# A change to a kernel

A Trainium2 kernel in raw Bass. Each change is traced through the code before it is run; then its result is given, and at the end why.

## The inputs

From the reference program:

~~~python
D_MODEL = 2048
BATCH = 1
SEQ = 256
DEPTH = 2
CHUNK = 64
Q_BLOCK = 128
HEAD_DIM = 128
N_HEADS = D_MODEL // HEAD_DIM
H_SB = N_HEADS // 3
H_FOX = N_HEADS // 3
H_DIFF = N_HEADS - H_SB - H_FOX
MIX_WIDTH = N_HEADS * HEAD_DIM
DIFF_HALF = HEAD_DIM // 2
N_IN = 3 * MIX_WIDTH + H_FOX
N_EXPERTS = 16
N_GROUPS = 4
EXPERTS_PER_GROUP = N_EXPERTS // N_GROUPS
TOP_K = 2
D_EXPERT = D_MODEL // 4
EPS = 1e-6
kernel_name = 'hybrid_diff_sb_fox_groupmoe_trunk'
_drawn_inputs = setup_inputs
def setup_inputs(seed: int = 0) -> dict:
    key = jax.random.key(seed)
    ks = jax.random.split(key, 24)
    f32 = jnp.float32
    nrm = lambda k, shape, sc: jax.random.normal(k, shape, f32) * sc
    gain = lambda k, shape: 1.0 + 0.02 * jax.random.normal(k, shape, f32)
    res_scale = (2.0 * DEPTH) ** -0.5
    return {
        'x': jax.random.normal(ks[0], (BATCH, SEQ, D_MODEL), f32),
        'attn_norm': gain(ks[1], (DEPTH, D_MODEL)),
        'w_in': nrm(ks[2], (DEPTH, D_MODEL, N_IN), D_MODEL ** -0.5),
        'b_forget': jax.random.uniform(ks[3], (DEPTH, H_FOX), f32, 1.0, 6.0),
        'qnorm_diff': gain(ks[4], (DEPTH, DIFF_HALF)),
        'knorm_diff': gain(ks[5], (DEPTH, DIFF_HALF)),
        'lam_q1': nrm(ks[6], (DEPTH, DIFF_HALF), 0.1),
        'lam_k1': nrm(ks[7], (DEPTH, DIFF_HALF), 0.1),
        'lam_q2': nrm(ks[8], (DEPTH, DIFF_HALF), 0.1),
        'lam_k2': nrm(ks[9], (DEPTH, DIFF_HALF), 0.1),
        'subln_diff': gain(ks[10], (DEPTH, HEAD_DIM)),
        'onorm_sb': gain(ks[11], (DEPTH, HEAD_DIM)),
        'qnorm_fox': gain(ks[12], (DEPTH, HEAD_DIM)),
        'knorm_fox': gain(ks[13], (DEPTH, HEAD_DIM)),
        'onorm_fox': gain(ks[14], (DEPTH, HEAD_DIM)),
        'w_out': nrm(ks[15], (DEPTH, MIX_WIDTH, D_MODEL), MIX_WIDTH ** -0.5 * res_scale),
        'ffn_norm': gain(ks[16], (DEPTH, D_MODEL)),
        'w_router': nrm(ks[17], (D_MODEL, N_EXPERTS), D_MODEL ** -0.5),
        'router_bias': nrm(ks[18], (N_EXPERTS,), 0.01),
        'w_gate': nrm(ks[19], (DEPTH, N_EXPERTS, D_MODEL, D_EXPERT), D_MODEL ** -0.5),
        'w_up': nrm(ks[20], (DEPTH, N_EXPERTS, D_MODEL, D_EXPERT), D_MODEL ** -0.5),
        'w_down': nrm(ks[21], (DEPTH, N_EXPERTS, D_EXPERT, D_MODEL), D_EXPERT ** -0.5 * res_scale),
    }
def setup_inputs(seed=0):
    import zlib
    import numpy as np
    out = dict(_drawn_inputs(seed))
    spreads = {}
    factors = {}
    for name, (base, spread) in spreads.items():
        noise = np.random.default_rng([zlib.crc32(name.encode()), seed]).standard_normal(out[name].shape)
        drawn = base * np.exp(spread * noise) if base else spread * noise
        out[name] = jnp.asarray(drawn.astype(out[name].dtype))
    for name, factor in factors.items():
        out[name] = (out[name] * factor).astype(out[name].dtype)
    return out
~~~

## The kernel

This version passes the check below. Parts that the changes do not touch are left out, as marked.

~~~python
from contextlib import ExitStack, contextmanager
import numpy as np
import concourse.bass as bass
from concourse import mybir
F32 = mybir.dt.float32
F32R = mybir.dt.float32r
I32 = mybir.dt.int32
U32 = mybir.dt.uint32
ALU = mybir.AluOpType
ACT = mybir.ActivationFunctionType
AX = mybir.AxisListType.X
P = 128
D, SEQ, DEPTH = 2048, 256, 2
NT = SEQ // P
NC = D // P
# ... lines 16 to 21 left out
NE, NG, F = 16, 4, D // 4
EG = NE // NG
EPS = 1e-6
SLOTS = P // 2
# ... lines 26 to 29 left out
UNIT = 4 * COLS
HALF = UNIT // 2
PART = 2 * D * F // (P * UNIT)
# ... lines 33 to 39 left out
DEEP_CUT = 6
# ... lines 41 to 62 left out
SMALL = _at
CN = {}
_at = 0
for _name, _n in (("ident", P), ("gains", DEPTH * 2 * NC), ("before", P), ("ones", P), ("before2", P), ("upto", P), ("after", P),
# ... lines 67 to 79 left out
def steps_at(after, late=None):
# ... lines 81 to 85 left out
        at.setdefault(n, []).append(i)
    return at
SCORE = steps_at(1)
SOFT = steps_at(2)
EXPS = steps_at(3)
WEIGH = steps_at(4)
MIDDLE = steps_at({"a": 5, "b": 6, "c": 5})
BACK = steps_at({"a": 6, "b": 8, "c": 6})
SUMMED = steps_at(7)
STICK = steps_at(9)
OUTPUT = steps_at({"a": 6, "b": 9, "c": 6}, 0)
OUT = steps_at({"a": 7, "b": 10, "c": 7}, 1)
# ... lines 98 to 108 stand in the diff
GATE_OUT = {"first": GATED_AT["first"] + DEEP_CUT, "mid": GATED_AT["mid"] + DEEP_CUT, "last": GATED_AT["last"] + 4}
GATE_SIGMOID = {"first": GATE_OUT["first"] + 1, "mid": GATE_OUT["mid"] + 2, "last": GATE_OUT["last"] + 2}
GATE_SILU = {"first": GATE_OUT["first"] + 2, "mid": GATE_OUT["mid"] + 4, "last": GATE_OUT["last"] + 2}
GATE_TURN = {"first": GATED_AT["first"] + 2, "mid": GATED_AT["mid"] + 2, "last": GATE_OUT["last"] - 1}
UP_OUT = DEEP_CUT - 1
UP_TURN = 1
UP_DONE = PLAN["last"].rindex("u")
LAST_UP_OUT = UP_DONE + 2
LAST_UP_TURN = UP_DONE + 1
LAST_GATED = UP_DONE + 3
LAST_ACT = UP_DONE + 5
LAST = NE - 2
END_BANK = (0, 1, 6, 7)
JOIN_BANK = (4, 2, 0, 6)
STORE = {PLAN["mid"].rindex("d") + DEEP_CUT - 3 * PART + k: n for n, k in enumerate((0, 1, 3, 5))}
def part_slot(h, kind):
    return (h if kind == "first" else h + 2 * PART) % DEEP_CUT
# ... lines 126 to 137 left out
    put("after", i > j)
    q = np.concatenate([np.broadcast_to(i, (P, P)), np.broadcast_to(i + P, (P, SEQ))], 1)
    k = np.concatenate([np.arange(P), np.arange(SEQ)])[None, :]
    put("ndist", np.where(k // 64 <= q // 64, -np.abs(q - k), -BIG))
    put("causal", np.where(j <= i, 0.0, -BIG))
    put("slot", np.arange(SLOTS)[None, :])
    put("fold", i % SLOTS == np.arange(SLOTS)[None, :])
    put("token", np.arange(P)[:, None] + P * np.arange(NT)[None, :] + 1)
    put("gcode", np.tile(NG - np.arange(NG), NT)[None, :])
    put("ecode", np.tile(NE - np.arange(NE), NT)[None, :])
    return t
FIXED = {
# ... lines 150 to 156 stand in the diff
    "qk_banked": (NH, 0), "qkT_ready": (NH, 0), "s_banked": (NH, 0), "z_ready": (HB, 0),
    "soft_ready": (HB, 0), "keep_ready": (HB, 0), "sum_ready": (HB, 0), "a_ready": (HB, 0),
    "aT_ready": (HB, 0), "neg_max": (HA + HC, 0), "exps_ready": (HA + HC, 0), "weights_ready": (HA, 0),
    "sums_ready": (HC, 0), "m_banked": (NH, 0), "wT_ready": (HA + HC, 0), "o_banked": (NH, 0),
    "o_ready": (NH, 0), "mix_scaled": (NH // 2, 0), "r_banked": (1, 0), "r_summed": (1, 0),
    "r_exp": (1, 0), "mask_ready": (1, 0),
    "rank_banked": (1, 0), "block_out": (NBLOCKS, 0), "cut_free": (2 * (IN_UNITS + OUT_UNITS), 2 * NE * EXP_UNITS + DEEP_CUT - CUT),
    "again_ready": (0, 1), "again_read": (0, 4), "chosen_ready": (0, 3), "slot_banked": (0, 2),
    "tables_ready": (0, 2),
}
class Tally:
    def __init__(self, e, sems, start=None, counted=()):
        self.e, self.sems = e, sems
        self.start = start or {}
        self.layer = 0
# ... lines 172 to 177 left out
    def due(self, k, n=1):
        e = self.e
        self.n[k] = self.n.get(k, 0) + n
        if k in self.reg:
            if k not in self.base:
                self.base[k] = e.snap(self.reg[k])
            value = self.base[k] + self.n[k]
        else:
            a, b = FIXED[k]
            value = self.start.get(k, 0) + self.n[k] + self.layer * a
            if b:
                if "rounds" not in self.base:
                    self.base["rounds"] = e.snap(self.rounds)
                value = value + self.base["rounds"] * b
        return value
    def fence(self):
        self.e.sem_inc(self.sems["fence"], 1)
    def by(self, k, n):
        return self.due(k, n - self.n.get(k, 0))
    def ahead(self, k, n):
        value = self.due(k, n)
        self.n[k] -= n
        return value
# ... lines 201 to 207 left out
    def loop(self, cm):
        self.fence()
# ... lines 210 to 217 left out
    def layers(self):
        for layer in range(DEPTH):
            self.layer = layer
            yield layer
# ... lines 222 to 225 left out
        self.layer = 0
    def decide(self):
        e = self.e
        e.wait_ge(self.sems["again_ready"], self.due("again_ready"))
        self.fence()
        e.reg_add(self.limit, self.limit, e.value_load(self.again, min_val=0, max_val=1))
        if self.tells:
            e.sem_inc(self.sems["again_read"], 1)
    @contextmanager
    def one_round(self):
        e = self.e
        self.fence()
# ... lines 238 to 247 left out
def trunk(nc, x_in, in_units, forget_w, out_units, expert_units, norms, small_in, const_in, router_in,
          rows_dram, picks_dram, out):
    with ExitStack() as ctx:
# ... lines 251 to 254 left out
        bank = [ctx.enter_context(nc.psum_tensor(f"bank{i}", [P, COLS], F32)) for i in range(8)]
        x = sb("x", [P, NT, D])
        xh = sb("xh", [P, NC, SEQ], F32R)
        xl = sb("xl", [P, NC, SEQ], F32R)
        proj = sb("proj", [P, NT, WIN])
        rows = sb("rows", [P, NT, D])
# ... lines 261 to 265 left out
        small = sb("small", [P, SMALL])
# ... lines 267 to 269 left out
        fc = sb("fc", [P, NC, 2 * FPAD], F32R)
        fcr = sb("fcr", [P, NC, FPAD])
        rt = sb("rt", [P, NC, 2 * NE], F32R)
# ... lines 273 to 279 left out
        gains = sb("gains", [P, 2, NC])
# ... lines 281 to 301 left out
        def sml(name):
            return small[:, SM[name][0]:SM[name][1]]
        ident, after, upto = cst("ident"), cst("after"), cst("upto")
        before, ones = cst("before"), cst("ones")
        strict = const[:, CN["before"][0]:CN["before2"][1]]
        score = wide[:, 0:4 * SPAN].rearrange("p (a b n) -> p a b n", a=2, b=2)
        chosen = wide[:, :].rearrange("p (t n s) -> p t n s", t=NT, n=NE)
        router_raw = rows[:, 0, 0:NC * NE].rearrange("p (c n) -> p c n", c=NC)
# ... lines 310 to 312 left out
        picked = [spare[:, 4 * D:5 * D], spare[:, 5 * D:6 * D], rows[:, 1, :], wide[:, :]]
        last_rows = rows[SLOTS:STACK, 0, :]
# ... lines 315 to 319 left out
        expert_out = [rows[0:SLOTS, b, :] for b in range(2)]
        stacked = [xh[:, b * (NC // 2):(b + 1) * (NC // 2), :].rearrange("p c (k n) -> p (c k) n", n=STACK)
# ... lines 322 to 333 left out
        S = {n: sem(n) for n in (
            "start_landed const_landed x_landed out_stored router_ready hi_ready lo_ready cut_free block_out "
            "xt_banked xt_hi xt_lo gate_out gate_turned up_out up_turned sigmoid act_ready act_hi act_lo "
            "out_ready out_free proj_free "
            "act_done dve_done fence").split() + [k for k in FIXED if k not in ("cut_free", "block_out", "raw_landed5", "raw_landed7")]}
# ... lines 339 to 349 left out
        def _(e):
# ... lines 351 to 362 left out
            for layer in t_.layers():
                with t_.loop(e.Fori(0, IN_UNITS // RAW)) as i:
                    load(in_units, layer * IN_UNITS + i * RAW)
                with t_.loop(e.Fori(0, OUT_UNITS // RAW)) as i:
                    load(out_units, layer * OUT_UNITS + i * RAW)
                e.wait_ge(S["proj_free"], t_.due("proj_free"))
                t_.fence()
                with t_.one_round():
                    load(expert_units, layer * (NE * EXP_UNITS), DEEP)
                    with t_.loop(e.Fori(1, NE * EXP_UNITS // DEEP)) as i:
                        load(expert_units, layer * (NE * EXP_UNITS) + i * DEEP, DEEP, DEEP)
                    t_.decide()
                    e.wait_ge(S["picks_landed1"], t_.due("picks_landed1", 16 * NT))
                    t_.fence()
            for j in range(4):
                e.wait_ge(S["x_cols"], t_.due("x_cols") + 4 * DEPTH)
                for t in range(NT):
                    c = slice(j * COLS, (j + 1) * COLS)
                    e.dma_start(out[t * P:(t + 1) * P, c], x[:, t, c]).then_inc(S["out_stored"], 16)
            e.wait_ge(S["out_stored"], 16 * 4 * NT)
        @block.gpsimd
# ... lines 384 to 389 stand in the diff
                e.dma_start(fcr[:, :, :], forget_w[bass.ds(layer, 1)].rearrange("o p c n -> (o p) c n"))\
                    .then_inc(S["small_landed"], 16)
                e.wait_ge(S["dT_ready"], t_.due("dT_ready"))
                t_.fence()
                for k in range(2):
                    e.dma_start(picks_dram[k * SEQ:(k + 1) * SEQ, :], x_in).then_inc(S["picks_filled"], 16)
                e.wait_ge(S["gain_free"], t_.due("gain_free"))
                t_.fence()
                e.dma_start(wide[:, :], norms[bass.ds(layer, 1)].to_broadcast([P, D]))\
                    .then_inc(S["gain_landed"], 16)
                for t in range(NT):
                    e.wait_ge(S["rows_ready"], t_.due("rows_ready"))
                    t_.fence()
                    e.dma_start(rows_dram[t * P:(t + 1) * P, :], rows[:, t, :]).then_inc(S["rows_stored"], 16)
                e.wait_ge(S["rows_stored"], t_.due("rows_stored", 16 * NT))
                e.wait_ge(S["picks_filled"], t_.due("picks_filled", 32))
                t_.fence()
                def gather(k):
                    e.indirect_dma_start(gathered[k % 2], None, rows_dram[:, :],
                                         bass.IndirectOffsetOnAxis(ap=tok_at[0:SLOTS, k % NE, :], axis=0),
                                         bounds_check=SEQ - 1, oob_is_err=False)\
                        .then_inc(S[f"gather_landed{k % 2}"], 16)
                def scatter(k):
                    e.wait_ge(S["out_ready"], t_.due("out_ready"))
                    t_.fence()
                    e.indirect_dma_start(picks_dram[:, :],
                                         bass.IndirectOffsetOnAxis(ap=put_at[0:SLOTS, k, :], axis=0),
                                         expert_out[k % 2], None,
                                         bounds_check=2 * SEQ - 1, oob_is_err=False)\
                        .then_inc(S[f"scattered{k % 2}"], 16)
                def freed(k):
                    e.wait_ge(S[f"scattered{k % 2}"], t_.due(f"scattered{k % 2}", 16))
                    t_.fence()
                    e.sem_inc(S["out_free"], 1)
# ... lines 424 to 430 stand in the diff
                            e.wait_ge(S["xt_banked"], t_.due("xt_banked", 2))
                            t_.fence()
                        if k + 2 == FIRST:
                            e.wait_ge(S["tables_ready"], t_.due("tables_ready"))
                            t_.fence()
                        if k + 2 < NE:
                            gather(k + 2)
                        if k >= 3:
                            freed(k - 3)
                        if 2 <= k < LAST + 2:
                            scatter(k - 2)
                    t_.decide()
                    for k in range(2 * NT):
                        if k % NT == 0:
                            slot = f"raw_landed{DEEP - 3 + k}"
                            e.wait_ge(S[slot], t_.due(slot, 16 * NE * EXP_UNITS // DEEP))
                            t_.fence()
                        e.dma_start(picked[k], picks_dram[k * P:(k + 1) * P, :])\
                            .then_inc(S[f"picks_landed{k // NT}"], 16)
# ... lines 450 to 455 stand in the diff
            t_ = tally(e, start={"block_out": 2}, counted=(
                "cut_free", "block_out", *(f"raw_landed{j}" for j in range(DEEP)),
                "xt_banked", "gate_turned", "act_ready", "out_free", "act_done"))
            normed = [i for j in sorted(NORMED) for i in NORMED[j]]
            def cut(h, slots=RAW, first=0):
                j = (first + h // 2) % slots
                if h % 2 == 0:
                    e.wait_ge(S[f"raw_landed{j}"], t_.due(f"raw_landed{j}", 16))
                e.wait_ge(S["cut_free"], t_.due("cut_free"))
                act_(wh[:, h % CUT, :], ring[j][:, h % 2 * HALF:(h % 2 + 1) * HALF], ACT.Copy)\
                    .then_inc(S["hi_ready"], 1)
            def part_cut(h, at, kind):
# ... lines 468 to 477 left out
            def normal_rows(t):
                act_(rows[:, t, :], rows[:, t, :], ACT.Copy, scale=stat[:, 2, t, 0:1]).then_inc(S["rows_ready"], 1)
            def turned_hi(g, gain, m):
                e.wait_ge(S["t_banked"], t_.due("t_banked"))
# ... lines 482 to 484 left out
                last.then_inc(S["t_hi"], 1)
# ... lines 486 to 493 left out
            for layer in t_.layers():
# ... lines 495 to 520 left out
                        for t, r in enumerate(ROWS):
                            c = 2 * t + k
                            last = act_(score[:, b, k, r], score[:, b, k, r], ACT.Exp,
                                        bias=soft[:, i % 3, 1, c:c + 1],
                                        accum_out=soft[:, i % 3, 2, c:c + 1])
                    last.then_inc(S["exps_ready"], 1)
                def turned(i):
                    if KIND[i] == "b":
                        e.wait_ge(S["sum_ready"], t_.due("sum_ready"))
                        act_(score[:, i % 2, 1, :], score[:, i % 2, 1, :], ACT.Exp).then_inc(S["a_ready"], 1)
                        return
                    e.wait_ge(S["m_banked"], t_.by("m_banked", i + 1))
                    if 2 <= i < LATE:
# ... lines 534 to 539 stand in the diff
                    for t in range(NT):
                        scale = inv_sum[:, HEADS[i][1], t:t + 1] if KIND[i] == "c" else 1.0
                        o = out_bank[i][:, t * HD:(t + 1) * HD]
                        act_(rows[:, t, i * HD:(i + 1) * HD], o, ACT.Copy, scale=scale)
                        last = act_(o, o, ACT.Square, scale=scale,
                                    accum_out=out_stat[:, 0, t, i:i + 1])
                    last.then_inc(S["o_ready"], 1)
                def head_squares(j):
                    e.wait_ge(S["block_out"], t_.by("block_out", j + 1))
                    for i in NORMED[j]:
                        if i != normed[0]:
                            e.wait_ge(S["sq_ready"], t_.by("sq_ready", normed.index(i)))
                        parts = 4 if KIND[i] == "a" else 2
# ... lines 553 to 608 left out
                for g in range(NC // 2):
# ... lines 610 to 614 left out
                for n in range(NC // 2 - LEAD, HALVES):
# ... lines 616 to 626 left out
                e.wait_ge(S["root_ready"], t_.due("root_ready"))
                e.wait_ge(S["rows_gained"], t_.due("rows_gained"))
                for t in range(NT):
                    normal_rows(t)
                def rows_hi(b, g, m=7):
                    e.wait_ge(S["xt_banked"], t_.due("xt_banked"))
                    act_(stacked[b][:, 8 * g:8 * g + 8, 0:SLOTS],
                         bank[m][:, :].rearrange("p (c n) -> p c n", n=SLOTS), ACT.Copy).then_inc(S["xt_hi"], 1)
                def half_done(n, h):
                    e.wait_ge(S["cut_free"], t_.ahead("cut_free", n + DEEP_CUT - h))
# ... lines 637 to 660 left out
                def step(b, k, kind, stores=True):
                    at = 0 if kind == "first" or b == 1 else 4
                    for h in range(len(PLAN[kind])):
                        part_cut(h, at, kind)
                        if h == DEEP_CUT - 1 and kind == "first":
                            for g in range(2):
                                rows_hi(0, g, (7, 5)[g])
                        if h == UP_OUT and kind != "first":
                            up_out()
                        if h == UP_OUT + 2 and kind != "first":
# ... lines 671 to 686 left out
                with t_.one_round():
                    step(0, 0, "first", stores=False)
                    step(1, 1, "mid", stores=False)
                    with t_.loop(e.Fori(0, NE // 2 - 2)) as i:
                        step(0, i * 2 + 2, "mid")
                        step(1, i * 2 + 3, "mid")
                    step(0, NE - 2, "mid")
                    step(1, NE - 1, "last")
                    t_.decide()
                    for h in range(PART):
# ... lines 697 to 699 left out
                    for k in range(4):
                        if k % 2 == 0:
                            half_done(PART - 2 + k // 2, PART - 1)
                        last_store(k)
                    t_.due("cut_free", DEEP_CUT - CUT)
                    e.wait_ge(S["last_out"], t_.due("last_out", 4))
                    e.sem_inc(S["out_ready"], 1)
        @block.tensor
        def _(e):
            mm = nc.tensor.matmul
            t_ = tally(e, start={"lo_ready": 2 * DEEP},
                       counted=("lo_ready", "block_out", "xt_lo", "gate_out", "up_out", "act_lo", "out_ready",
                                "gather_landed0", "gather_landed1"))
            def three(out, at, tok, rh, rl, start, stop):
                mm(out, xh[:, at, tok], rh, start=start, stop=False)
                mm(out, xh[:, at, tok], rl, start=False, stop=False)
                return mm(out, xl[:, at, tok], rh, start=False, stop=stop)
# ... lines 717 to 719 left out
            def turn_group(src, g, m):
# ... lines 721 to 725 left out
                last.then_inc(S["t_banked"], 1)
            def few_columns(first, n, w, chunks):
                for c in chunks:
                    for t in range(NT):
                        o = bank[first + t][:, 0:2 * n]
                        for k in (0, 1) if c < NC - 1 else (1, 0):
                            if k == 0:
                                last = mm(o, xh[:, c, t * P:(t + 1) * P], w[:, c, :], start=(c == 0),
                                          stop=(c == NC - 1))
                            else:
                                mm(o[:, 0:n], xl[:, c, t * P:(t + 1) * P], w[:, c, 0:n], start=False, stop=False)
# ... lines 737 to 757 left out
            def scores(i):
# ... lines 759 to 766 left out
                if g == "a":
                    for k in range(2):
                        half = slice(64 * k, 64 * k + 64)
                        for t, r in enumerate(ROWS):
                            last = mm(score_bank[k][:, r], qT[half, t * P:(t + 1) * P],
                                      kT[half, 0:(t + 1) * P], start=True, stop=True)
                elif g == "b":
                    mm(score_bank[0][:, 0:SEQ], kT[:, 0:P], qT[:, :], start=True, stop=True)
                    last = mm(score_bank[0][:, SEQ:SPAN], kT[:, P:SEQ], qT[:, P:SEQ], start=True, stop=True)
                else:
                    for t, r in enumerate(ROWS):
                        mm(score_bank[0][:, r], qT[:, t * P:(t + 1) * P], kT[:, 0:(t + 1) * P],
                           start=True, stop=False)
                        last = mm(score_bank[0][:, r], ident[0:HC, h:h + 1].to_broadcast([HC, P]),
                                  ndcT[:, 0:(t + 1) * P], start=False, stop=True)
                last.then_inc(S["s_banked"], 1)
            def middle(i):
# ... lines 784 to 788 left out
                if KIND[i] == "b":
                    keep = score[:, b, 0, :]
                    e.wait_ge(S["keep_ready"], t_.due("keep_ready"))
                    mm(middle_bank[:, 0:P], after, keep[:, 0:P], start=True, stop=True)
                    mm(middle_bank[:, P:SEQ], after, keep[:, P:SEQ], start=True, stop=False)
                    mm(middle_bank[:, P:SEQ], ones, keep[:, SEQ:SPAN], start=False, stop=True)
                    last = mm(middle_bank[:, SEQ:SPAN], after, keep[:, SEQ:SPAN], start=True, stop=True)
# ... lines 796 to 803 left out
            def output(i):
                at, w = V_AT[i], weights[i]
                if i in (LATE, LATE + 4):
                    e.wait_ge(S["block_out"], t_.ahead("block_out", 1))
# ... lines 808 to 818 left out
                mm(out_bank[i][:, 0:HD], w[:, 0:P], proj[:, 0, at:at + HD], start=True, stop=True)
                for u in range(NT):
                    last = mm(out_bank[i][:, HD:2 * HD], w[:, (1 + u) * P:(2 + u) * P],
                              proj[:, u, at:at + HD], start=(u == 0), stop=(u == 1))
                last.then_inc(S["o_banked"], 1)
            def turn_gathered(b, g, m=7):
                if g == 0:
                    e.wait_ge(S[f"gather_landed{b}"], t_.due(f"gather_landed{b}", 16))
                if m == 7:
                    e.wait_ge(S["xt_lo"], t_.due("xt_lo"))
                t_.fence()
                for c in range(8):
                    at = (8 * g + c) * P
# ... lines 832 to 837 stand in the diff
                    last = mm(bank[6][:, at + k * SLOTS:at + (k + 1) * SLOTS], wide_act[:, k * P:(k + 1) * P],
                              cst("fold"), start=True, stop=True)
                last.then_inc(S[turned], 1)
            def up_half(b, m, h, j):
                e.wait_ge(S["lo_ready"], t_.due("lo_ready"))
                for c in range(2):
                    k = slice(c * COLS, (c + 1) * COLS)
                    mm(bank[m][:, :], stacked[b][:, 2 * h + c, :], high[j][:, k], start=(h + c == 0),
                       stop=False)
                    last = mm(bank[m][:, :], stacked[b][:, 2 * h + c, :], low[j][:, k], start=False,
                              stop=(h == PART - 1 and c == 1))
                last.then_inc(S["cut_free"], 1)
            def down_half(h, j, end=False):
# ... lines 851 to 857 left out
                for c in range(2):
# ... lines 859 to 861 left out
                    mm(o, left_of[:, k, 0:STACK], high[j][:, r], start=(k == 0), stop=False)
                    mm(o, left_of[:, k, 0:STACK], low[j][:, r], start=False, stop=False)
                    last = mm(o, left_of[:, k, SLOTS:SLOTS + STACK], high[j][:, r], start=False, stop=(k == 3))
                last.then_inc(S["cut_free"], 1)
            def list_slots(experts):
                if experts[0] in (0, FIRST, EARLY):
                    e.wait_ge(S["chosen_ready"], t_.due("chosen_ready"))
                for k in experts:
                    for t in range(NT):
                        last = mm(bank[2 if k < FIRST else 4][0:SLOTS, 4 * k:4 * k + 4], chosen[:, t, k, :], info[:, t, k, :],
                                  start=(t == 0), stop=(t == NT - 1))
                if experts[-1] == NE - 1:
                    pair = [chosen[:, t, LAST:NE, :].rearrange("p n s -> p (n s)") for t in range(NT)]
                    for t in range(NT):
                        mm(bank[4][:, 4 * NE:4 * NE + 4], pair[t], info[:, t, NE - 1, :], start=(t == 0),
                           stop=(t == NT - 1))
                    for t in range(NT):
                        last = e.transpose(bank[4][:, (1 + t) * P:(2 + t) * P], pair[t], ident)
                if experts[-1] in (FIRST - 1, NE - 1):
                    last.then_inc(S["slot_banked"], 1)
            def join():
                for j in range(4):
                    e.wait_ge(S["last_out"], t_.due("last_out"))
                    for t in range(NT):
                        last = mm(bank[JOIN_BANK[j] + t][:, :], back[t],
                                  rows[:, 0, j * COLS:(j + 1) * COLS], start=True, stop=True)
                    last.then_inc(S["joined"], 1)
                e.wait_ge(S["out_ready"], t_.due("out_ready"))
# ... lines 890 to 895 stand in the diff
                        up_half(b, "gu".index(part), n, part_slot(h, kind))
                    if h == UP_TURN and kind != "first":
# ... lines 898 to 903 stand in the diff
                        turn_act(4 * SLOTS, "up_out", "up_turned")
                if kind != "last":
                    e.wait_ge(S["xt_lo"], t_.ahead("xt_lo", 1))
            e.sem_inc(S["cut_free"], CUT)
            e.wait_ge(S["start_landed"], 32)
            e.wait_ge(S["router_ready"], 2)
            for layer in t_.layers():
                def forget(n):
                    if 8 <= n < 16:
                        if n == 8:
                            e.wait_ge(S["const_landed"], 16)
                            e.wait_ge(S["f_lo"], t_.due("f_lo"))
# ... lines 916 to 918 left out
                    if n == 18:
                        e.wait_ge(S["logf_ready"], t_.due("logf_ready"))
                        for t in range(NT):
                            for u in range(t + 1):
                                last = mm(bank[6][:, t * HC:(t + 1) * HC], upto if u == t else ones,
# ... lines 924 to 932 left out
                def next_rows(h):
                    if h >= 4:
                        at_least("t_lo", NC + h - 3)
                    if h == 4:
                        e.wait_ge(S["block_out"], t_.ahead("block_out", 1))
# ... lines 938 to 941 left out
                for g in range(NC // 2):
                    if g % 2 == 0:
                        e.wait_ge(S["x_cols"], t_.due("x_cols"))
                    if g == 2:
                        e.wait_ge(S["x_cols"], t_.ahead("x_cols", 2))
# ... lines 947 to 951 left out
                for n in range(4, HALVES):
                    if n < NC // 2:
                        at_least("t_lo", n + 1)
                    if 0 <= n - IN_HALVES < NC // 2:
                        at_least("t_lo", NC // 2 + max(MIX_BANK.index(2), n - IN_HALVES + 1))
# ... lines 957 to 966 left out
                    for g in MIXED.get(n, ()):
                        at_least("mix_scaled", g + 1)
                        if g in (0, 4):
                            e.wait_ge(S["block_out"], t_.ahead("block_out", 1))
                        if g >= 2:
                            at_least("t_lo", NC // 2 + g - 1)
                        turn_group(rows, g, MIX_BANK[g])
# ... lines 974 to 976 left out
                for g in range(6, 8):
                    turn_group(x, g, 4 + g % 4)
                for g in range(4, 8):
                    at_least("t_lo", NC + g + 1)
                    last = route_rows(g)
                last.then_inc(S["r_banked"], 1)
                e.wait_ge(S["mask_ready"], t_.due("mask_ready"))
                for t in range(NT):
                    for u in range(t + 1):
                        mm(bank[5][:, t * NE:(t + 1) * NE], before if u == t else ones, route[:, 7, u, :],
                           start=(u == 0), stop=(u == t))
                for t in range(NT):
# ... lines 989 to 1004 stand in the diff
                        step(0, "mid")
                    step(1, "last")
                    t_.decide()
                    for h in range(PART):
                        down_half(h, part_slot(h, "end"), end=True)
                    join()
        @block.vector
        def _(e):
            v = nc.vector
            t_ = tally(e, start={"cut_free": CUT, "block_out": 2}, tells=False,
                       counted=("hi_ready", "xt_hi", "sigmoid", "act_hi", "up_turned", "dve_done"))
            def cut(h, slots=RAW, first=0):
                e.wait_ge(S["hi_ready"], t_.due("hi_ready"))
                v.tensor_tensor(wl[:, h % CUT, :],
                                ring[(first + h // 2) % slots][:, h % 2 * HALF:(h % 2 + 1) * HALF],
# ... lines 1020 to 1052 left out
            def turned_lo(g, gain, m):
                e.wait_ge(S["t_hi"], t_.due("t_hi"))
# ... lines 1055 to 1065 left out
                view = ap.rearrange("p (h n) -> p h n", h=n)
                width = view.shape[2]
                return v.tensor_tensor(view, view, r.unsqueeze(2).to_broadcast([P, n, width]), ALU.mult)
            e.sem_inc(S["lo_ready"], 2 * DEEP)
            e.wait_ge(S["start_landed"], 32)
            e.wait_ge(S["router_ready"], 1)
            v.tensor_tensor(rt[:, :, NE:2 * NE], router_raw, rt[:, :, 0:NE].bitcast(F32), ALU.subtract)\
                .then_inc(S["router_ready"], 1)
            e.wait_ge(S["router_ready"], 2)
            e.wait_ge(S["x_landed"], 16 * NT)
            e.sem_inc(S["block_out"], 2)
            e.sem_inc(S["x_ready"], NT)
            e.sem_inc(S["x_cols"], 4)
            e.sem_inc(S["again_read"], 4)
            e.sem_inc(S["out_ready"], 1)
            e.sem_inc(S["xt_lo"], 1)
            e.sem_inc(S["out_free"], 2)
            def layer_gains(at):
                v.tensor_copy(gains[:, :, :].rearrange("p k c -> p (k c)"), const[:, at])\
                    .then_inc(S["gains_ready"], 1)
            layer_gains(slice(CN["gains"][0], CN["gains"][0] + 2 * NC))
            for layer in t_.layers():
                e.sem_inc(S["x_cols"], 4)
                e.wait_ge(S["gains_ready"], t_.due("gains_ready"))
                def forget_parts():
                    e.wait_ge(S["small_landed"], t_.due("small_landed", 32))
                    e.wait_ge(S["f_hi"], t_.due("f_hi"))
                    v.tensor_tensor(fc[:, :, FPAD:], fcr[:, :, :], fc[:, :, 0:FPAD].bitcast(F32), ALU.subtract)\
                        .then_inc(S["f_lo"], 1)
                def scales():
                    v.tensor_scalar(sml("gqa"), sml("gqa"), 64.0 ** -0.5, None, ALU.mult)
                    v.tensor_scalar(sml("gqc"), sml("gqc"), float(HD) ** -0.5, None, ALU.mult)
# ... lines 1098 to 1124 left out
                def gain_rows(j):
                    c = slice(j * COLS, (j + 1) * COLS)
                    for t in range(NT):
                        ins = v.tensor_tensor(rows[:, t, c], x[:, t, c], wide[:, c], ALU.mult)
                    return ins
                def head_norms(j):
                    heads = NORMED[j]
                    if not heads:
                        e.wait_ge(S["block_out"], t_.by("block_out", j + 1))
                        e.sem_inc(S["qk_ready"], 1)
# ... lines 1135 to 1240 left out
                def out_norms(first, end):
                    at_least("o_ready", 2 * end)
                    inverse_root(out_stat, 2 * first, 2 * end, {HD: (2 * first, 2 * end)})
                    for g in range(first, end):
                        k = slice(2 * g, 2 * g + 2)
                        for t in range(NT):
                            ins = scaled_heads(rows[:, t, 2 * g * HD:(2 * g + 2) * HD], out_stat[:, 2, t, k], 2)
                        ins.then_inc(S["mix_scaled"], 1)
                    if end == NH // 2:
                        e.sem_inc(S["gain_free"], 1)
                        e.sem_inc(S["proj_free"], 1)
# ... lines 1252 to 1301 left out
                for g in range(NC // 2):
                    turned_lo(g, layer_gain(0), 4 + g % 4)
                    cut(g)
                for n in range(NC // 2 - LEAD, HALVES):
# ... lines 1306 to 1312 left out
                e.sem_inc(S["x_ready"], NT)
                gain_rows(OUT_UNITS // 4 - 1).then_inc(S["rows_gained"], 1)
# ... lines 1315 to 1322 left out
                e.sem_inc(S["root_ready"], 1)
# ... lines 1324 to 1401 left out
                layer_gains(bass.ds((layer + 1) * (2 * NC) + CN["gains"][0], 2 * NC))
# ... lines 1403 to 1410 left out
                def rows_lo(b, g, m=7):
                    e.wait_ge(S["xt_hi"], t_.due("xt_hi"))
                    k = slice(8 * g, 8 * g + 8)
                    v.tensor_tensor(stacked[b][:, k, SLOTS:STACK], bank[m][:, :].rearrange("p (c n) -> p c n", n=SLOTS),
                                    stacked[b][:, k, 0:SLOTS].bitcast(F32), ALU.subtract).then_inc(S["xt_lo"], 1)
# ... lines 1416 to 1429 left out
                def choose(a, b):
                    v.tensor_tensor(chosen[:, :, a:b, :],
                                    cst("slot").unsqueeze(1).unsqueeze(1).to_broadcast([P, NT, b - a, SLOTS]),
                                    route[:, 3, :, a:b].unsqueeze(3).to_broadcast([P, NT, b - a, SLOTS]),
                                    ALU.is_equal).then_inc(S["chosen_ready"], 1)
# ... lines 1435 to 1472 left out
                def add_last(j):
                    e.wait_ge(S["joined"], t_.due("joined"))
# ... lines 1475 to 1477 left out
                    ins.then_inc(S["x_cols"], 1)
                def ask_again():
                    e.wait_ge(S["again_read"], t_.due("again_read", 4))
                    v.tensor_scalar(left[:, :], left[:, :], -float(SLOTS), None, ALU.add).then_inc(S["dve_done"], 1)
                    e.wait_ge(S["dve_done"], t_.due("dve_done"))
                    v.tensor_reduce(more[0:1, 0:1], left[0:1, :], AX, ALU.max).then_inc(S["dve_done"], 1)
                    e.wait_ge(S["dve_done"], t_.due("dve_done"))
                    v.tensor_scalar(again[0:1, 0:1], more[0:1, 0:1], 0.0, None, ALU.is_gt)\
                        .then_inc(S["again_ready"], 1)
                    v.tensor_scalar(R(3), R(3), -float(SLOTS), None, ALU.add).then_inc(S["dve_done"], 1)
                    e.wait_ge(S["dve_done"], t_.due("dve_done"))
                def step(b, kind):
# ... lines 1490 to 1498 stand in the diff
                            ask_again()
                        if h == UP_OUT + 1 and kind != "first":
                            gated()
                        if h == UP_OUT + 3 and kind != "first":
                            act_lo()
                        if h == GATE_SILU[kind]:
                            gate_silu()
                        if h in XT_MOVE[kind]:
                            rows_lo(1 - b, XT_MOVE[kind][h])
                        if h == LAST_GATED and kind == "last":
                            gated()
                        if h == LAST_ACT and kind == "last":
                            act_lo((0, STACK), SLOTS, last_actT)
                with t_.one_round():
# ... lines 1513 to 1519 stand in the diff
                        step(0, "mid")
                    step(1, "last")
                    t_.decide()
                    for h in range(PART):
                        part_cut(h, 4, "end")
                    add_picks(0)
                    e.wait_ge(S["dve_done"], t_.due("dve_done", NT))
                    add_picks(1)
                    e.wait_ge(S["dve_done"], t_.due("dve_done", NT))
                    for j in range(4):
                        add_last(j)
                    e.wait_ge(S["x_cols"], t_.due("x_cols", 0) + 12)
                    e.sem_inc(S["out_free"], NE - LAST)
                e.sem_inc(S["x_ready"], NT)
_INS = ("x", "in_units", "forget_w", "out_units", "expert_units", "norms", "small", "const", "router")
def kernel(x, attn_norm, w_in, b_forget, qnorm_diff, knorm_diff, lam_q1, lam_k1, lam_q2, lam_k2,
# ... lines 1536 to 1553 left out
    for k in range(1, NE):
        taken = {"g": iter(range(F // P)), "u": iter(range(F // P)), "d": iter(range(F // P))}
        for part in PLAN["mid" if k < NE - 1 else "last"][::2]:
# ... lines 1557 to 1559 left out
    forget = w_in[:, :, WIN:].reshape(DEPTH, NC, P, HC).transpose(0, 2, 1, 3)
    forget = np.concatenate([forget, np.zeros((DEPTH, P, NC, FPAD - HC), np.float32)], 3)
    small = np.zeros((DEPTH, P, SMALL), np.float32)
    def put(name, a):
        small[:, :, SM[name][0]:SM[name][1]] = a
# ... lines 1565 to 1575 left out
    gain = np.stack([np.asarray(attn_norm), np.asarray(ffn_norm)], 1).reshape(DEPTH * 2 * NC, P)
    const[:, CN["gains"][0]:CN["gains"][1]] = gain.T
    arrays = dict(zip(_INS, (
        x.reshape(SEQ, D), by_columns(w_in[:, :, np.concatenate(columns)]).reshape(-1, P, UNIT), forget,
        by_columns(w_out[:, head_rows]).reshape(-1, P, UNIT), experts.reshape(-1, P, UNIT),
        np.asarray(ffn_norm).reshape(DEPTH, D), small, const,
        w_router.reshape(NC, P, NE).transpose(1, 0, 2))))
# ... lines 1583 to 1586 left out
    rows_dram = nc.dram_tensor("expert_rows", (SEQ, D), F32, kind="Internal").ap()
    picks_dram = nc.dram_tensor("picks", (2 * SEQ, D), F32, kind="Internal").ap()
    out = nc.dram_tensor("out_rows", (SEQ, D), F32, kind="ExternalOutput").ap()
    trunk(nc, *args, rows_dram, picks_dram, out)
    r = run(nc, [arrays], core_ids=[0])
    return r.results[0]["out_rows"].reshape(1, SEQ, D)
~~~

## The check

Each version is built for the chip and then run in the instruction-level simulator with its race detector on. The run must end, and the outputs must be finite and agree with the reference within bounds. A version can fail by a data race, a semaphore race, a deadlock, NaN or inf, wrong values, a read of memory that it has not written, or a refusal by the build. The simulator fills memory that was never written with NaN and refuses most reads of bytes that still belong to an earlier tile.

## Change 1, to the kernel above

~~~diff
--- before.py
+++ after.py
@@ -98,11 +98,13 @@
 PAIR = {39: (0, 2), 68: (2, 4), 92: (4, 5), 96: (5, 6), 99: (6, 8)}
 MIXED = {91: (0,), 92: (1,), 93: (2,), 94: (3,), 97: (4,), 98: (5,), 100: (6, 7)}
 MIX_BANK = (0, 1, 0, 1, 2, 3, 2, 3)
-XT = {"mid": {PART + 3: 0, 2 * PART: 1}, "first": {2: 0, PART: 1}, "last": {}}
+XT = {"mid": {PART + 3: 0, 2 * PART: 1}, "first": {6: 0, PART: 1}, "last": {}}
 XT_MOVE = {f: {h + DEEP_CUT + 1: g for h, g in at.items()} for f, at in XT.items()}
 FIRST = 2
 TABLES = 12
 EARLY = 6
+LISTED = {5: range(6, 9), 6: range(9, 12), 7: range(12, NE)}
+SECOND = PART // 2
 PLAN = {"first": "g" * PART + "u" * PART, "mid": "gggguuggddggdduudduudduu",
         "last": "g" * PART + "dd" + "u" * PART + "dddddd", "end": "d" * PART}
 GATED_AT = {kind: PLAN[kind].rindex("g") for kind in ("first", "mid", "last")}
@@ -150,7 +152,7 @@
     "gain_landed": (16, 0), "small_landed": (32, 0), "rows_stored": (16 * NT, 0),
     "raw_landed5": (0, 2 * NE * EXP_UNITS), "raw_landed7": (0, 2 * NE * EXP_UNITS), "picks_filled": (32, 0), "picks_landed0": (0, 16 * NT), "picks_landed1": (0, 16 * NT), "last_out": (0, 4),
     "joined": (0, 4), "x_ready": (2 * NT, 0), "x_cols": (4, 4), "sq_ready": (HA + HC, 0), "gains_ready": (1, 0), "rows_squared": (2, 0),
-    "rows_ready": (NT, 0), "rows_gained": (1, 0), "root_ready": (1, 0), "gain_free": (1, 0), "t_banked": (3 * NC // 2, 0), "t_hi": (3 * NC // 2, 0),
+    "rows_ready": (NT, 0), "rows_gained": (1, 0), "rows_back": (0, 16 * NT), "root_ready": (1, 0), "gain_free": (1, 0), "t_banked": (3 * NC // 2, 0), "t_hi": (3 * NC // 2, 0),
     "t_lo": (3 * NC // 2, 0), "qk_ready": (IN_UNITS // 4 - 1, 0), "f_hi": (1, 0), "f_lo": (1, 0), "f_banked": (1, 0), "f_ready": (1, 0),
     "f_log": (1, 0), "logf_ready": (1, 0), "lam_dots": (1, 0), "lam_exp": (1, 0), "d_banked": (1, 0),
     "d_ready": (1, 0), "d_turned": (1, 0), "dT_ready": (1, 0),
@@ -384,6 +386,8 @@
         def _(e):
             t_ = tally(e, start={"out_ready": 1},
                        counted=("xt_banked", "out_ready", "scattered0", "scattered1"))
+            e.dma_start(small[0:1, :], small_in[0:1, 0, :]).then_inc(S["rows_back"], 16)
+            e.wait_ge(S["rows_back"], 16)
             for layer in t_.layers():
                 e.dma_start(small[:, :], small_in[bass.ds(layer, 1)].rearrange("o p n -> (o p) n"))\
                     .then_inc(S["small_landed"], 16)
@@ -424,7 +428,6 @@
                 with t_.one_round():
                     e.wait_ge(S["tables_ready"], t_.due("tables_ready"))
                     t_.fence()
-                    gather(0)
                     gather(1)
                     for k in range(NE + 1):
                         if k < NE:
@@ -450,6 +453,11 @@
                     for k in range(2):
                         e.wait_ge(S[f"picks_landed{k}"], t_.due(f"picks_landed{k}", 16 * NT))
                     e.wait_ge(S["out_ready"], t_.due("out_ready", NE - LAST))
+                    e.wait_ge(S["joined"], t_.due("joined", 4))
+                    e.wait_ge(S["x_cols"], t_.ahead("x_cols", 0) + 9)
+                    t_.fence()
+                    for t in range(NT):
+                        e.dma_start(rows[:, t, :], rows_dram[t * P:(t + 1) * P, :]).then_inc(S["rows_back"], 16)
         @block.scalar
         def _(e):
             act_ = nc.scalar.activation
@@ -534,6 +542,8 @@
                         e.wait_ge(S["o_banked"], t_.by("o_banked", i - 1))
                     act_(weights[i], middle_bank[:, 0:SPAN], ACT.Copy).then_inc(S["wT_ready"], 1)
                 def output(i):
+                    if i == 0:
+                        e.wait_ge(S["rows_back"], t_.due("rows_back", 0) + 16)
                     e.wait_ge(S["o_banked"], t_.by("o_banked", i + 1))
                     if KIND[i] == "c":
                         e.wait_ge(S["sums_ready"], t_.due("sums_ready"))
@@ -832,6 +842,16 @@
                     last = e.transpose(bank[m][:, c * SLOTS:(c + 1) * SLOTS], gathered[b][:, at:at + P],
                                        ident[0:SLOTS, 0:SLOTS])
                 last.then_inc(S["xt_banked"], 1)
+            def pick_rows(g, m):
+                if g == 0:
+                    e.wait_ge(S["rows_back"], t_.due("rows_back", 0) + 16)
+                    e.wait_ge(S["xt_lo"], t_.due("xt_lo"))
+                for c in range(8):
+                    k = 8 * g + c
+                    for t in range(NT):
+                        last = mm(bank[m][:, c * SLOTS:(c + 1) * SLOTS], rows[:, t, k * P:(k + 1) * P],
+                                  chosen[:, t, 0, :], start=(t == 0), stop=(t == NT - 1))
+                last.then_inc(S["xt_banked"], 1)
             def turn_act(at, out, turned):
                 e.wait_ge(S[out], t_.due(out))
                 for k in range(F // P):
@@ -890,6 +910,8 @@
             def step(b, kind):
                 for h, part in enumerate(PLAN[kind]):
                     n = PLAN[kind][:h].count(part)
+                    if h == SECOND and kind == "first":
+                        e.wait_ge(S["xt_lo"], t_.ahead("xt_lo", 1))
                     if part == "d":
                         down_half(n, part_slot(h, kind))
                     else:
@@ -898,6 +920,8 @@
                         turn_act(4 * SLOTS, "up_out", "up_turned")
                     if h == GATE_TURN[kind]:
                         turn_act(0, "gate_out", "gate_turned")
+                    if kind == "first" and h in LISTED:
+                        list_slots(LISTED[h])
                     if h in XT[kind]:
                         turn_gathered(1 - b, XT[kind][h])
                     if h == LAST_UP_TURN and kind == "last":
@@ -989,16 +1013,15 @@
                     last = mm(bank[5][:, NT * NE:(NT + 1) * NE], ones, route[:, 7, t, :],
                               start=(t == 0), stop=(t == NT - 1))
                 last.then_inc(S["rank_banked"], 1)
+                e.wait_ge(S["rows_ready"], t_.due("rows_ready", NT))
                 with t_.one_round():
                     e.sem_inc(S["cut_free"], DEEP_CUT - CUT)
                     e.wait_ge(S["out_ready"], t_.ahead("out_ready", 1))
                     list_slots(range(FIRST))
+                    for g in range(2):
+                        pick_rows(g, (7, 5)[g])
                     list_slots(range(FIRST, EARLY))
-                    list_slots(range(EARLY, NE))
-                    for g in range(2):
-                        turn_gathered(0, g, (7, 5)[g])
                     e.wait_ge(S["xt_lo"], t_.due("xt_lo"))
-                    e.wait_ge(S["xt_lo"], t_.ahead("xt_lo", 1))
                     step(0, "first")
                     with t_.loop(e.Fori(0, NE // 2 - 1)):
                         step(1, "mid")
@@ -1490,9 +1513,10 @@
                     at = 0 if kind == "first" or b == 1 else 4
                     for h in range(len(PLAN[kind])):
                         part_cut(h, at, kind)
-                        if h == DEEP_CUT - 1 and kind == "first":
-                            for g in range(2):
-                                rows_lo(0, g, (7, 5)[g])
+                        if h < 2 and kind == "first":
+                            rows_lo(0, h, (7, 5)[h])
+                        if h == 2 and kind == "first":
+                            choose(EARLY, NE)
                         if h == TABLES and kind == "first":
                             tables(FIRST, NE)
                             last_tables()
@@ -1513,7 +1537,6 @@
                     choose(0, FIRST)
                     choose(FIRST, EARLY)
                     tables(0, FIRST)
-                    choose(EARLY, NE)
                     step(0, "first")
                     with t_.loop(e.Fori(0, NE // 2 - 1)):
                         step(1, "mid")
~~~

### Trace

1. Hunks in order.
- `XT["first"]` goes from 2 to 6, so the first-step move goes from h=9 to h=13. New `LISTED` and `SECOND = PART // 2`. With UNIT 2048, PART is 8 and SECOND is 4.
- `FIXED` gains `rows_back`: 32 per round, none per layer.
- gpsimd: a start DMA into `small[0:1]` (+16) with a wait. `gather(0)` removed. At round end, waits on `joined` and `x_cols`, then two DMAs into `rows` (+32).
- Scalar: `output(0)` waits `rows_back`.
- Tensor: new `pick_rows` on banks 7 and 5, an `xt_lo` wait at h=4, list_slots in h=5..7, a `rows_ready` wait.
- Vector: `rows_lo(0, h)` at h=0,1. `choose(EARLY, NE)` at h=2.

2. Is `pick_rows` legal and right? `mm(bank[m][:, c * SLOTS:...], rows[:, t, k * P:(k + 1) * P], chosen[:, t, 0, :], start=(t == 0), stop=(t == NT - 1))`. Stationary [128 tokens,128 features], moving [128 tokens,64 slots], output [128,64]. Both operands are F32 in SBUF. Eight chunks of 64 fill 512 columns, one bank. Each two-matmul group closes before the next starts, so bit clearing costs no partial sum. The layout is that of the transposes it replaces.

3. Does `chosen` also match tokens that did not pick the expert? `info` could hide that in list_slots. In `join`, the transposed pair selects rows straight into tokens, and a per-slot scale could not mask tokens. The mask must therefore be in `chosen`. The computation of R(3) is left out. Empty slots give zeros.

4. Are `rows` ready in round 0? Tensor waits `t_.due("rows_ready", NT)`: 2 in layer 0, 4 in layer 1. Both `normal_rows` increment it on completion. `rows_back` asks 16, given by the start DMA. `chosen` for expert 0: list_slots(range(2)) has waited `chosen_ready` for `choose(0, FIRST)`, and TensorE runs matmuls in order. Written before read.

5. Could expert output overwrite `rows` before the pick or the store to DRAM finishes? `expert_out` is written after down matmuls in the mid step, later in TensorE order than the pick. Before them, `turn_gathered(1, 0)` waits `gather_landed1`, and that gather was issued after the `rows_stored` wait. Ordered.

6. Round 1 or layer 1: the reload. gpsimd waits both `picks_landed`, `joined` 4, and `x_cols`. With L layers and r rounds before, vector has given 4+4(L+1)+4r = 4L+4r+8 before add_last, and the wait asks 4L+4r+9. So add_last(0) has completed, after both add_picks with their `dve_done` waits. That frees `picked[2] = rows[:, 1, :]`. `joined` frees `rows[:, 0]`. Scatters of experts 0..13 are waited by `freed(k - 3)` for k up to 16. No reader of `rows` remains.

7. `rows_back` totals 16+32 per finished round. Tensor and scalar ask `due(...,0)+16` = 16, 48, 80. Both DMAs must finish for 48; the Trainium skill's DMA page warns that a partial count says nothing, and the wait is for the full sum. The next reload cannot begin before the present round's join, so no later increment fills an earlier wait. The start DMA has its own wait before `small` is loaded again.

8. Does layer 1 write `rows` before the reload lands? The printed first write, `act_(rows[:, t, i * HD:...])`, sits in `output` after the new wait. The output destination of the head squares and of early norms is left out. The rewrite of `rows_dram` follows scalar's wait through `rows_ready`. The final round's reload has no later `wait_ge` on `rows_back`; its target has no later printed reader or writer.

9. `xt_lo` by hand: start gives 1. `pick_rows(0)` asks 1, then `due` asks 2 (rows_lo(0,0)). At h=4 `ahead` asks 3 (rows_lo(0,1)). Halves 0..3 read stacked chunks 0..7, exactly g=0, and h=4 starts on chunk 8. At h=6 turn_gathered asks 3; at h=8 it asks 4, from vector h=13; the end asks 5, from h=15. Same total as before.

10. Scalar still performs `rows_hi(0, g)` at h=5, while vector now waits `xt_hi` at h=0. A cycle? Scalar cuts 0..5 need the six free slots, which tensor completes with `sem_inc(S["cut_free"], DEEP_CUT - CUT)` before anything, plus landed ring slots 0..2. Nothing printed makes those cuts wait on vector; the body of scalar's part_cut is left out. `xt_banked` comes from the picks, which need chosen, rows, `xt_lo` 1 and, ahead of them on TensorE, an `out_ready` count given before the round. Scalar reaches h=5 and vector is released.

11. The wait at tensor h=8 for `xt_lo` 4: cut 13 reuses the slot of half 7, already freed. Gate matmuls ended at h=7, and gate output at h=13 does not need the h=9 turn. Scalar's sigmoid at h=14 does, but by then its h=13 move is done. Vector's h=12 `tables` waits `slot_banked`, posted at tensor h=7, while cut 12 needs only half 6. No cycle.

12. LISTED h=5: `experts[0]` is 6, so `chosen_ready` is waited; vector gives it at h=2, before its cut 3. Ranges 6..8, 9..11, 12..15 cover EARLY..NE once. NE-1 triggers pair transposes and `slot_banked`. These write bank 4, while up_half accumulates in banks 0 and 1 and turns use 6 and 7. `ask_again`, which shifts R(3), follows last_tables at h=12, after the moved choose.

13. Bank 5 held the rank totals. The vector reads precede `choose(0, FIRST)` on its FIFO, and tensor waited that before picking. In round 1 the join reads of 4..7 also precede choose. `turn_gathered` at h=6 on bank 7 waits `xt_lo` 3, after both engines' reads of it. No collision.

14. gather semaphores: tensor drops one `gather_landed0` wait as gpsimd drops one gather, and that key is counted on tensor. gpsimd's `xt_banked` pair is still met, by the two picks. `gathered[0]` is first filled by gather(2). What stale bytes its empty slots keep depends on left-out table code; gather(1) depends on the same property in its own buffer.

15. Weighing: no printed line fails. The riskiest new access is the DMA reload of `rows`, closed on its front by the `joined` and `x_cols` +9 waits and behind by the `rows_back` waits. What remains is an unseen early writer of `rows` in the next layer, which would be a race. The forecast is a pass.

Verdict before the run: it passes the check (chance of passing: 77 in 100).

### Result

The version passed the check. It also gave the right result on a Trainium2 chip.

## Why change 1 passed

A near version failed with a data race:

~~~text
RaceCondition: Single-core race (core 0)
READ(xh) without proper synchronization with prior op WRITE(xh) which is Activation instruction #433, but this READ is only synchronized with Activation instructions through #427.
Prior Instruction I-2651 : ACT Activation wait:S[xt_banked]>=R[Activation_tmp_2648] out=[dt.float32r@xh_set:[[4096, 128], [128, 8], [1, 64]]] in=[dt.float32@bank7_set:[[512, 128], [1, 512]], 0, 1, 0] func=ActivationFunctionType.Copy  update:S[xt_hi]++1
[cut]
~~~

From that version to this one:

~~~diff
--- before.py
+++ after.py
@@ -387,4 +387,6 @@
             t_ = tally(e, start={"out_ready": 1},
                        counted=("xt_banked", "out_ready", "scattered0", "scattered1"))
+            e.dma_start(small[0:1, :], small_in[0:1, 0, :]).then_inc(S["rows_back"], 16)
+            e.wait_ge(S["rows_back"], 16)
             for layer in t_.layers():
                 e.dma_start(small[:, :], small_in[bass.ds(layer, 1)].rearrange("o p n -> (o p) n"))\
@@ -452,5 +454,6 @@
                         e.wait_ge(S[f"picks_landed{k}"], t_.due(f"picks_landed{k}", 16 * NT))
                     e.wait_ge(S["out_ready"], t_.due("out_ready", NE - LAST))
-                    e.wait_ge(S["x_cols"], t_.ahead("x_cols", 0) + 12)
+                    e.wait_ge(S["joined"], t_.due("joined", 4))
+                    e.wait_ge(S["x_cols"], t_.ahead("x_cols", 0) + 9)
                     t_.fence()
                     for t in range(NT):
@@ -540,6 +543,6 @@
                     act_(weights[i], middle_bank[:, 0:SPAN], ACT.Copy).then_inc(S["wT_ready"], 1)
                 def output(i):
-                    if i == 0 and layer:
-                        e.wait_ge(S["rows_back"], t_.due("rows_back", 0) + 1)
+                    if i == 0:
+                        e.wait_ge(S["rows_back"], t_.due("rows_back", 0) + 16)
                     e.wait_ge(S["o_banked"], t_.by("o_banked", i + 1))
                     if KIND[i] == "c":
@@ -842,5 +845,6 @@
             def pick_rows(g, m):
                 if g == 0:
-                    e.wait_ge(S["rows_back"], t_.due("rows_back", 0) + 1)
+                    e.wait_ge(S["rows_back"], t_.due("rows_back", 0) + 16)
+                    e.wait_ge(S["xt_lo"], t_.due("xt_lo"))
                 for c in range(8):
                     k = 8 * g + c
@@ -1099,5 +1103,4 @@
             e.sem_inc(S["out_ready"], 1)
             e.sem_inc(S["xt_lo"], 1)
-            e.sem_inc(S["rows_back"], 1)
             e.sem_inc(S["out_free"], 2)
             def layer_gains(at):
~~~

The easiest thing to break was the `xt_lo` count on TensorE. Vector's start code gives one credit, `e.sem_inc(S["xt_lo"], 1)`. The old `turn_gathered(0, 0, 7)` used it up. `pick_rows` replaces that call, and in this version it also spends the credit: `e.wait_ge(S["xt_lo"], t_.due("xt_lo"))` asks 1. The wait before `step(0, "first")` then asks 2, which only `rows_lo(0, 0)` gives. The wait at `SECOND` asks 3, given by `rows_lo(0, 1)`. Halves 0 to 3 read chunks 0 to 7, and half 4 starts at chunk 8, so each read of `stacked[0]` follows its writes.

The near version lacked that line. Its wait before the step asked 1, already met by the start credit, and the one at half 4 asked 2. `up_half` could therefore read `xh` before ScalarE wrote it. The message fits: a write of `xh` from bank 7 that counts up `xt_hi`, and a read synchronised only to earlier Activation instructions. It does not name the reader. Likely the pair is `rows_hi(0, 0)` and the first `up_half`. The rule, from the code and the message, is that a credit raised at the start proves nothing about a later write. The near version is not run on a chip here.

The trace in hindsight. The forecast was right. Step 9 decided it: it counts 1, 2, 3 at the pick, the step and half 4, then 3, 4 and 5, against vector's supply of 1 plus `rows_lo` at h=0, 1, 13 and 15. The recount agrees, as do 16, 48, 80 for `rows_back` and 4L+4r+9 for `x_cols`. Step 9 did not say that dropping the pick's wait would let the start credit pass for a move, which is the near version's fault. Steps 3, 8, 10 and 14 rested on left-out lines: the mask in `chosen`, early writers of `rows`, scalar's `part_cut`, and stale gathered rows. The pass answers them for the runs made, and the chip result was right too; neither shows the unseen lines.

To carry over. When a call that used up a semaphore's start credit is replaced by another producer, recount every later wait on that semaphore and check that the first read of the new data cannot be met by the credit.
